# A change to a kernel

A Trainium2 kernel in raw Bass. Each change is traced through the code before it is run; then its result is given, and at the end why.

## The inputs

From the reference program:

~~~python
D_MODEL = 1024
BATCH = 1
SEQ = 512
DEPTH = 1
CHUNK = 64
N_LEFT_CHUNKS = 8
BAND = (N_LEFT_CHUNKS + 1) * CHUNK
D_MIX = D_MODEL
D_ATTN = D_MIX // 2
HEAD_DIM = 64
N_HEADS = D_ATTN // HEAD_DIM
D_POOL = D_MIX - D_ATTN
POOL_WINDOWS = (2, 4, 8, 16)
N_POOL_GROUPS = len(POOL_WINDOWS)
POOL_GROUP_DIM = D_POOL // N_POOL_GROUPS
REL_CLIP = 128
N_REL = 2 * REL_CLIP + 1
D_FF = 2816
D_IN = 3 * D_ATTN + D_POOL
EPS = 1e-6
NEG_INF = -1e30
N_DIFF_HEADS = 4
DIFF_HEAD_DIM = 64
DIFF_V_DIM = 2 * DIFF_HEAD_DIM
DIFF_WIDTH = N_DIFF_HEADS * DIFF_V_DIM
N_MLSTM_HEADS = 4
MLSTM_QK_DIM = 64
MLSTM_V_DIM = 128
MLSTM_WIDTH = N_MLSTM_HEADS * MLSTM_V_DIM
MIX_WIDTH = DIFF_WIDTH + MLSTM_WIDTH
CONV_WIDTH = 4
Q_BLOCK = 128
D_FF_2 = 4 * D_MODEL
ROPE_THETA = 10000.0
IN_WIDTH = sum(IN_SIZES)
IN_OFFSETS = tuple(int(o) for o in np.cumsum(IN_SIZES)[:-1])
CONV_CH = 2 * N_MLSTM_HEADS * MLSTM_QK_DIM
_drawn_inputs = setup_inputs
def setup_inputs(seed=0):
    out = dict(first_inputs(seed))
    for name, value in second_inputs(seed + 1).items():
        if name != "x":
            out[name + "_2"] = value
    return out
def setup_inputs(seed=0):
    import zlib
    import numpy as np
    out = dict(_drawn_inputs(seed))
    spreads = {}
    factors = {'q_norm': 4.405, 'k_norm': 4.821, 'conv_b_2': 8.0, 'b_igate_2': 8.0, 'lambda_k2_2': 6.17}
    for name, (base, spread) in spreads.items():
        noise = np.random.default_rng([zlib.crc32(name.encode()), seed]).standard_normal(out[name].shape)
        drawn = base * np.exp(spread * noise) if base else spread * noise
        out[name] = __import__('jax').numpy.asarray(drawn.astype(out[name].dtype))
    for name, factor in factors.items():
        out[name] = (out[name] * factor).astype(out[name].dtype)
    return out
~~~

## The kernel

This version passes the check below. Parts that the changes do not touch are left out, as marked.

~~~python
from contextlib import ExitStack
import numpy as np
import concourse.bass as bass
from concourse import mybir
ALU = mybir.AluOpType
ACT = mybir.ActivationFunctionType
F32 = mybir.dt.float32
F32R = mybir.dt.float32r
P = 128
S = 512
TT = S // P
D = 1024
DT = D // P
EPS = 1e-6
BIG = 1e30
N_REL, REL_ROW = 257, 384
# ... lines 17 to 20 left out
DH = 4
# ... lines 22 to 27 left out
RING = 4
# ... lines 29 to 81 left out
HID, NHID = numbered([("f1_up0", HALF), ("f1_up1", FT - HALF), ("f2_up0", HALF), ("f2_up1", FT - HALF),
                      ("f3_up0", HALF), ("f3_up1", HALF)])
GEN, _ = numbered([("f1", 8), ("m1", 8), ("f2", 8), ("m2", 8), ("f3", 32)])
X_NEW, _ = numbered([("input", 8), ("f2", 8), ("post", 4)])
X_ORDER = (0, 1, 6, 7, 3, 2, 4, 5)
X_TURNED, _ = numbered([("input", 8), ("m2", 8)])
TOKEN_SQ, _ = numbered([("input", 4), ("mix", 8), ("x", 4), ("out", 8)])
TOKEN_STD, _ = numbered([("mix", 4), ("out", 4)])
F3_ORDER = (0, 4, 1, 5, 2, 6, 3, 7)
SQ, _ = numbered([("m1", 8), ("f2", 8), ("m2", 16)])
SPREAD, _ = numbered([("f1", 1), ("m1", 1), ("f2", 1), ("m2", 1)])
NORM = {n: i for i, n in enumerate(["m1", "f2", "m2"])}
GAINS = ["ffn1_norm", "mix_norm", "ffn2_norm", "final_norm", "norm_mix_pre_2", "norm_mlp_pre_2"]
def build(nc, t):
    with ExitStack() as ctx:
        def sb(name, shape, dt=F32, stack=ctx):
            return stack.enter_context(nc.sbuf_tensor(name, shape, dt))
        def sem(name):
            return ctx.enter_context(nc.semaphore(name))
        with ExitStack() as s:
            x = sb("x", [P, DT, S], F32, s)
        x_low = sb("x_low", [P, DT, S], F32R)
        part = []
# ... lines 105 to 111 stand in the diff
            with ExitStack() as s:
                w_raw.append(sb(f"w_raw{r}", [P, 1024], F32, s))
            w_low.append(sb(f"w_low{r}", [P, 1024], F32R))
        w_high = [sb(f"w_high{r}", [P, 1024], F32R) for r in range(RING)]
        const = sb("const", [P, C_ALL])
        gains = sb("gains", [P, len(GAINS), DT])
        ones_r = sb("ones_r", [P, P], F32R)
        rstd = sb("rstd", [P, S])
        sq = sb("sq", [P, 2, S])
        sq_sum = sb("sq_sum", [P, 2, S])
        std_col = sb("std_col", [P, 2 * TT])
        r_col = sb("r_col", [P, 4 * TT])
        eps_col = sb("eps_col", [P, 1])
        head_std = sb("head_std", [P, TT * 2 * HEADS])
        head_rstd = sb("head_rstd", [P, TT * 2 * HEADS])
        mix_ss = sb("mix_ss", [P, 2, TT])
        mix_std = sb("mix_std", [P, TT])
        mix_r = sb("mix_r", [P, TT])
        pre_ss = sb("pre_ss", [P, TT])
        pre_q = sb("pre_q", [P, 2, TT])
        out_ss = sb("out_ss", [P, 2, TT])
        out_std = sb("out_std", [P, TT])
# ... lines 134 to 204 left out
        x_tok = over[2][:, 0:8, :].rearrange("p a b -> p (a b)").rearrange("p (t d) -> p t d", t=TT)
        qk_raw = over[2][:, 8:16, :]
        by_token = lambda a: a.rearrange("p a b -> p (a b)").rearrange("p (t d) -> p t d", t=TT)
        mixed = by_token(over[2][:, 0:8, :])
        x_turn = by_token(over[2][:, 8:16, :])
# ... lines 210 to 215 left out
        def turn_bank(t, n):
            return bank[(2, 4, 6, 4)[t] + n // 4][:, n % 4 * P:(n % 4 + 1) * P]
        def f3_half(t, c):
            return over[1][:, (12 if c else 4) + t, :]
        def f3_out(t, c):
            return over[1][:, (8 if c else 0) + t, :]
        def f3_in(k):
            return (part[1][:, k, :], part[1][:, 8 + k, :]) if k < 4 else (f3_rest[:, k - 4, :], f3_rest[:, k, :])
        def out2_bank(c, t):
            return bank[(6, 7, 1, 0)[t] if c else t]
        def f3_bank(c, t):
            return bank[(RES["f3_dn0"] + t) % BANKS if c else 4 + t]
        o_diff = over[1][:, 4:8, :]
        mqk_raw = x[:, 0:4, :]
        gate_o = x[:, 0:4, :]
        mv_raw = x[:, 4:8, :]
        plain = over[2][:, 8:13, :].rearrange("p a b -> p (a b)").rearrange("p (b n) -> p b n", n=P)
        def pool_bank(j):
            return bank[3 + j]
        def plain_unit(c, q):
            first, step = (15 - 5 * q, 6) if c else (q + 1, 5)
            return plain[:, first:first + step * q + 1:step, :]
# ... lines 238 to 243 stand in the diff
        def num_bank(h, j):
            return (6, 7, 1)[(2 * h + j // 2) % 3]
        bank = [ctx.enter_context(nc.psum_tensor(f"bank{i}", [P, S], F32)) for i in range(8)]
        landed = [sem(f"landed{r}") for r in range(RING)]
        x_in = [sem(f"x_in{c}") for c in range(4)]
        ident_in, const_in = sem("ident_in"), sem("const_in")
        small_in, rel_in = sem("small_in"), sem("rel_in")
        bias_in = [sem(f"bias_in{n}") for n in range(4)]
        rel_padded, rel_stored, rel_repeated, bias_cleared = sem("rel_padded"), sem("rel_stored"), sem("rel_repeated"), sem("bias_cleared")
        consts_made, small_made = sem("consts_made"), sem("small_made")
        w_hi, w_lo, w_used = sem("w_hi"), sem("w_lo"), sem("w_used")
        acc_ready, acc_free = sem("acc_ready"), sem("acc_free")
        x_new, xt_hi, xt_lo = sem("x_new"), sem("xt_hi"), sem("xt_lo")
        sq_ready, sq_added = sem("sq_ready"), sem("sq_added")
        stat_ready, std_ready, rcol_ready, recip_ready = sem("stat_ready"), sem("std_ready"), sem("rcol_ready"), sem("recip_ready")
        bc_ready, rstd_ready = sem("bc_ready"), sem("rstd_ready")
        z_ready, s_ready, t_ready, hid_hi, hid_done = sem("z_ready"), sem("s_ready"), sem("t_ready"), sem("hid_hi"), sem("hid_done")
        ev_hi = sem("ev_hi")
        v1 = sem("dve_step")
        pool_step = sem("pool_step")
        gate_in, gain_in, lam_made, lam_summed = sem("gate_in"), sem("gain_in"), sem("lam_products_ready"), sem("lam_summed")
        pads_zero = sem("pads_zero")
# ... lines 266 to 348 left out
        out_stored, x_spilled, y_final = sem("out_stored"), sem("x_spilled"), sem("out_part_ready")
# ... lines 350 to 355 left out
            "qk_full_ready"))
        h_turned, h_rows_hi, h_rows_lo = sem("head_rstd_turned"), sem("head_rows_hi"), sem("head_rows_lo")
        e_rturned, e_rows_hi, e_rows_lo = sem("d_rstd_turned"), sem("d_rows_hi"), sem("d_rows_lo")
        select_made, select4_made = sem("head_select_made"), sem("select4_made")
        a_score, a_biased, a_exp, a_turned, a_thi, a_tlo, a_weighed, a_ohi, a_olo = (sem(n) for n in (
            "scores_ready", "scores_biased", "exp_ready", "probs_turned", "turned_hi",
            "turned_lo", "values_weighed", "head_out_hi", "head_out_lo"))
        a_recip, a_spread, a_spread_out, a_normed = sem("sums_inverted"), sem("inverses_spread"), sem("inverses_copied"), sem("head_out_normed")
        far_copied = sem("far_copied")
        pool_done, pd_hi, pd_lo = sem("pooled"), sem("pooled_hi"), sem("pooled_lo")
        x_scaled = sem("x_scaled")
        g_abs, g_exp, g_ln, g_rows, g_turn, g_cols = (sem(n) for n in (
            "gate_abs", "gate_exp", "gate_ln", "gate_rows_ready", "gate_turned", "gate_cols_ready"))
        rope_in_sem = sem("rope_tables_in")
        rows_filled = sem("rows_filled")
        tables_scaled = sem("rope_tables_scaled")
        r_perm, r_cos = [sem("rope_swapped0"), sem("rope_swapped1")], sem("rope_cos_ready")
        r_full = sem("rope_ready")
        e_score, e_biased, e_exp, e_prob, e_turned, e_kept, e_out, e_sq, e_copied, e_stat, e_var, e_std, e_rec, e_bc, e_full, e_hi, e_lo = (
            sem("d_" + n) for n in ("scores_ready", "scores_masked", "exp_ready", "probs_ready", "probs_turned",
                                    "turned_kept", "out_ready", "sq_ready", "out_copied", "stat_added",
                                    "variance_ready", "std_ready", "rstd_ready", "bc_ready", "normed", "normed_hi", "normed_lo"))
# ... lines 378 to 383 stand in the diff
                                    "normed", "normed_hi", "normed_lo"))
        block = ctx.enter_context(nc.Block())
        @block.sync
        def _(sp):
            sp.dma_start(const[:, 0:P], t["const"][:, 0:P]).then_inc(ident_in, 16)
            for c in range(4):
                cols = slice(2 * P * c, 2 * P * (c + 1))
                sp.dma_start(x_tok[:, :, cols], t["x"][0].rearrange("(t p) d -> p t d", p=P)[:, :, cols]).then_inc(x_in[c], 16)
                if c == 0:
                    fetch(sp, 0, w_dram["ffn1_w_gate"][:, :, 0:P])
            fetch(sp, 1, w_dram["ffn1_w_up"][:, :, 0:P])
            sp_up(sp, "f1_up0", ("ffn1_w_gate", "ffn1_w_up"), 0, HALF)
            sp_down(sp, "f1_dn0", "ffn1_w_down", 0, HALF)
            sp_up(sp, "f1_up1", ("ffn1_w_gate", "ffn1_w_up"), HALF, FT - HALF)
            sp_down(sp, "f1_dn1", "ffn1_w_down", HALF, FT - HALF)
            sp_cols(sp, "qk", "w_in", 8, 0)
            sp_rows(sp, "v", "w_in", S * 2)
            for j in range(4):
                fetch(sp, BLK["u"] + j, w_dram["w_in"][:, :, 3 * S + (3 - j) * P:3 * S + (4 - j) * P])
            fetch(sp, BLK["poolw"], t["pool_w"][0].rearrange("g c d -> c g d"))
            sp_cols(sp, "out1", "w_out", 8, 0)
            sp.wait_ge(qk_full_ready, 8)
# ... lines 406 to 416 left out
            def swap_halves(i):
                sp.wait_ge(acc_free, RES["dqk"] + i + 1)
                if i >= 2:
                    sp.wait_ge(r_full, i - 1)
# ... lines 421 to 432 left out
            def row(name):
                src = t[name][0].copy()
                return bass.AP(src.tensor, src.offset, [[0, P], [1, D]])
            sp.wait_ge(r_full, 8)
# ... lines 437 to 439 left out
            sp.wait_ge(e_biased, 8 * DH)
# ... lines 441 to 456 left out
        def _(act):
            def load(dst, src):
                SMALL.append(1)
# ... lines 460 to 478 left out
            def load_smalls(n):
# ... lines 480 to 484 left out
                if n == 1:
                    act.wait_ge(rel_stored, 16)
                    one = rel_pad_dram[0:1, 0:1].copy()
                    act.dma_start(rel_rep_dram, bass.AP(one.tensor, one.offset, [[0, P], [1, HEADS * REL_ROW]])).then_inc(rel_repeated, 16)
            def split_hi(b, it=None, step=0):
# ... lines 490 to 500 left out
                for piece in block_parts(b, it):
                    last = act.copy(piece(w_high[b % RING]), piece(w_raw[b % RING]))
                last.then_inc(w_hi, 1)
# ... lines 504 to 518 left out
            def norm_copy(name, dst, extra=0):
                act.wait_ge(bc_ready, SPREAD[name] + 1 + extra)
                act.copy(dst[:], bank[5][:]).then_inc(rstd_ready, 1)
            def up(name, dst, gated, head=None):
                per = 2 if gated else 4
                tiles = FT - HALF if (gated and name.endswith("1")) else HALF
                def turn(it):
                    for j in range(per):
# ... lines 527 to 547 left out
                        act.copy(dst[:, bass.ds(idx, 1), :] if it is not None else dst[:, idx, :],
# ... lines 549 to 583 left out
            def ffn(f, hid):
# ... lines 585 to 587 left out
                def each(n):
                    if f == 1 and n == 0:
                        act.wait_ge(small_in, 16 * len(SMALL))
                        act.wait_ge(const_in, 16)
                        act.copy(ones_r[:], CI(C_ONES)).then_inc(ev_hi, 1)
# ... lines 593 to 603 left out
            def bias_load(h):
                if h >= 4:
                    act.wait_ge(a_biased, 2 * TT * (h // 2 - 1))
                for row0, width in ((0, 192), (64, 256)):
                    at = REL_ROW * h + P - 1 - row0
                    first = rel_rep_dram[row0:row0 + 1, at:at + 1].copy()
# ... lines 610 to 617 left out
            for i in range(8):
# ... lines 619 to 621 left out
                if i == 3:
                    act.copy(head_select[:], const[:, C_HROW:C_HROW + 2 * S]).then_inc(select_made, 1)
# ... lines 624 to 633 left out
            act.copy(head_rows[0:2 * HEADS, :], bank[5][0:2 * HEADS, :]).then_inc(h_rows_hi, 1)
# ... lines 635 to 643 left out
            def a_turned_even(w):
# ... lines 645 to 648 left out
                act.copy(plain_unit(0, q), bank[6][:, 0:(q + 1) * P].rearrange("p (k n) -> p k n", n=P)).then_inc(a_thi, 1)
            def d_keep_turned(w):
# ... lines 651 to 654 left out
                act.copy(plain_unit(h % 2, q),
                         bank[6 + w % 2][:, 0:(q + 1) * P].rearrange("p (k n) -> p k n", n=P)).then_inc(e_kept, 1)
            def pooled_hi(j):
                act.wait_ge(pool_done, j + 1)
                act.copy(part[1][:, 4 + j, :], u_pad[:, 3 - j, PAD:]).then_inc(pd_hi, 1)
            def a_spread_copy(p):
# ... lines 661 to 663 left out
                act.copy(a_bc[:, p % 2, :], bank[2][:]).then_inc(a_spread_out, 1)
            def a_pair_hi(p):
                act.wait_ge(a_normed, p + 1)
                act.copy(part[1][:, p, :], a_full[:, p % 2, :]).then_inc(a_ohi, 1)
# ... lines 668 to 703 left out
            def x_copy(g):
                t_, half = divmod(g, 2)
                act.wait_ge(x_turned, X_TURNED["m2"] + g + 1)
                act.activation(x_turn[:, t_, half * S:(half + 1) * S], bank[4 + half][:], ACT.Identity,
                               scale=r_col[:, t_:t_ + 1]).then_inc(x_kept, 1)
                if half:
                    act.wait_ge(x_kept, g + 1)
                    act.dma_start(x_spill[:, t_, :], x_turn[:, t_, :]).then_inc(x_spilled, 16)
            act.wait_ge(x_new, X_NEW["f2"] + DT)
            split_hi(BLK["gate"] + AHEAD)
            split_hi(BLK["dqk"] + AHEAD)
            act.copy(select4[:], const[:, C_SEL4:C_SEL4 + TT * P]).then_inc(select4_made, 1)
            norm_std("m2")
            act.wait_ge(rcol_ready, 1)
            act.activation(std_col[:, TT:2 * TT], r_col[:, 3 * TT:4 * TT], ACT.Sqrt, scale=1.0 / D, bias=eps_col[:]).then_inc(std_ready, 1)
            norm_copy("m2", rstd)
            act.wait_ge(acc_free, RES["gate"] + 1)
            act.activation(scan[:, 2, :], scan[:, 1, :], ACT.Abs, bias=gate_b[0:MH, 1:2]).then_inc(g_abs, 1)
            act.wait_ge(g_abs, 1)
            act.activation(scan[:, 2, 0:S], scan[:, 2, 0:S], ACT.Exp, scale=-1.0).then_inc(g_exp, 1)
            act.wait_ge(g_exp, 1)
            act.activation(scan[:, 2, 0:S], scan[:, 2, 0:S], ACT.Ln, bias=1.0).then_inc(g_ln, 1)
            def rope_in(i):
                act.wait_ge(acc_ready, RES["dqk"] + i + 1)
                if i >= 4:
# ... lines 729 to 747 stand in the diff
                               scale=r_col[:, TT + i:TT + i + 1]).then_inc(acc_free, 1)
            def d_expo(u):
                n = (u // 2 % TT + 1) * P
                act.wait_ge(e_biased, u + 1)
                if u >= 6:
                    act.wait_ge(e_turned, u // 2 - 2)
                act.activation(d_p[:, u % 6, 0:n], d_s[:, u % 2, 0:n], ACT.Exp, scale=-1.0,
                               bias=d_min[:, u:u + 1], accum_out=d_sum[:, u:u + 1]).then_inc(e_exp, 1)
            def d_square(h):
                act.wait_ge(e_out, h + 1)
                if h >= 2:
                    act.wait_ge(e_stat, h - 1)
                act.activation(sq[:, h % 2, :], bank[h % 2][:], ACT.Square).then_inc(e_sq, 1)
                act.copy(o_diff[:, h, :], bank[h % 2][:]).then_inc(e_copied, 1)
            def value_raw(k):
                act.wait_ge(acc_ready, RES["mv"] + k + 1)
                act.activation(mv_raw[:, k, :], bank[3][:], ACT.Identity, scale=r_col[:, TT + k:TT + k + 1]).then_inc(acc_free, 1)
            def m_expo(u):
                h, k = divmod(u, TT)
                act.wait_ge(m_diag, h + 1)
                if u >= 3:
                    act.wait_ge(m_prod, u - 2)
                last = act.activation(m_e[:, u % 3, 0:P], m_dm[:, h % 2, k, :], ACT.Exp, bias=a_col[:, k, h:h + 1])
                if k < TT - 1:
                    last = act.activation(m_e[:, u % 3, P:S - k * P], bank[0][:, (k + 1) * P:], ACT.Exp, bias=a_col[:, k, h:h + 1])
                last.then_inc(m_exp, 1)
            def conv_hi(i):
                act.wait_ge(c_act, i + 1)
                act.wait_ge(e_score, 8 * (i + 1))
                act.activation(part[1][:, 8 + i, :], c_acc[:, i, :], ACT.Copy, scale=0.0625 if i < 2 else 0.5).then_inc(c_hi, 1)
            def value_copy(k):
                if k == 0:
                    act.wait_ge(e_out, DH)
                act.wait_ge(acc_free, RES["mv"] + k + 1)
                act.copy(mv_plain[:, k, :, 0:P], mv_raw[:, k, :].rearrange("p (h c) -> p h c", h=MH)).then_inc(mv_ready, 1)
            act.wait_ge(x_spilled, 16 * TT)
            for w in range(4 * DH + 8):
# ... lines 785 to 788 left out
                if w < 4 * DH:
# ... lines 790 to 793 left out
                if 2 <= w < 4 * DH + 2:
# ... lines 795 to 823 left out
            def d_normed_hi(h):
                act.wait_ge(e_full, h + 1)
                act.copy(part[1][:, 4 + h, :], d_full[:, h % 2, :]).then_inc(e_hi, 1)
            for u in range(MH * TT + 5):
# ... lines 828 to 831 left out
                if u == 1:
                    act.wait_ge(e_var, 1)
                    act.activation(head_std[:, 0:TT * DH], head_std[:, 0:TT * DH], ACT.Sqrt).then_inc(e_std, 1)
                if u == 4:
                    act.wait_ge(e_rturned, 1)
                    act.copy(rstd_rows[0:DH, :], bank[2][0:DH, :]).then_inc(e_rows_hi, 1)
# ... lines 838 to 924 left out
        def _(dve):
# ... lines 926 to 930 left out
            def split_lo(b, it=None, step=0):
# ... lines 932 to 937 left out
                for piece in block_parts(b, it):
                    last = dve.tensor_tensor(piece(w_low[b % RING]), piece(w_raw[b % RING]), piece(w_high[b % RING]).bitcast(F32),
                                             ALU.subtract)
                last.then_inc(w_lo, 1)
# ... lines 942 to 944 left out
            def residual_lo(gen, n, g, dst):
                dve.wait_ge(xt_hi, GEN[gen] + n + 1)
                dve.scalar_tensor_tensor(dst[:, 8 + n, :], x[:, n, :], gains[:, g, n:n + 1], dst[:, n, :].bitcast(F32),
                                         ALU.mult, ALU.subtract).then_inc(xt_lo, 1)
# ... lines 949 to 956 left out
            def up(name, dst, gated, head=None):
                per = 2 if gated else 4
                tiles = FT - HALF if (gated and name.endswith("1")) else HALF
                def turn(it):
                    for j in range(per):
# ... lines 962 to 988 left out
                        dve.tensor_tensor(low_of(dst, place, idx, it), ff_t[:, j % 2, :], place.bitcast(F32), ALU.subtract).then_inc(hid_done, 1)
# ... lines 990 to 1012 left out
            for n in range(DT):
                dve.wait_ge(xt_hi, GEN["f1"] + n + 1)
                dve.scalar_tensor_tensor(part[0][:, 8 + n, :], x_bank(n)[:], gains[:, 0, n:n + 1], part[0][:, n, :].bitcast(F32),
                                         ALU.mult, ALU.subtract).then_inc(xt_lo, 1)
# ... lines 1017 to 1024 left out
            def pad_rows():
# ... lines 1026 to 1030 left out
                last = rel_rows[:, N_REL - 1:N_REL].copy()
                backwards = bass.AP(last.tensor, last.offset, [list(last.ap[0]), [-1, N_REL]])
                dve.tensor_scalar(rel_back[:, REL_ROW - N_REL:], backwards, far[:], -1.0, ALU.subtract, ALU.mult).then_inc(rel_padded, 1)
# ... lines 1034 to 1037 left out
            def small_products():
                dve.wait_ge(small_in, 16 * len(SMALL))
                for i in range(2):
                    last = dve.tensor_tensor(lam_pr[0:64, i:i + 1], lam_in[0:64, 2 * i:2 * i + 1],
                                             lam_in[0:64, 2 * i + 1:2 * i + 2], ALU.mult)
                last.then_inc(lam_made, 1)
# ... lines 1044 to 1046 left out
            def lam_finish():
                dve.wait_ge(ev_hi, 3)
                link(dve.tensor_tensor(neg_lam[:], lam_ex[:, 1:2], lam_ex[:, 0:1], ALU.subtract))
# ... lines 1050 to 1085 left out
            dve.tensor_tensor(head_rows[32:32 + 2 * HEADS, :], bank[5][0:2 * HEADS, :], head_rows[0:2 * HEADS, :].bitcast(F32),
                              ALU.subtract).then_inc(h_rows_lo, 1)
            for i in range(8):
# ... lines 1089 to 1091 left out
                dve.scalar_tensor_tensor(over[1][:, i, :], qk_raw[:, i, :], qk_gain[:, i // 4:i // 4 + 1],
                                         bank[6 + i % 2][:], ALU.mult, ALU.mult).then_inc(qk_full_ready, 1)
            for i in range(TT):
                acc = result(RES["v"] + i)
                dve.tensor_scalar(over[2][:, i, :], acc[:], r_col[:, i:i + 1], None, ALU.mult).then_inc(acc_free, 1)
# ... lines 1097 to 1123 left out
            def a_pair_lo(p):
                dve.wait_ge(a_ohi, p + 1)
                dve.tensor_tensor(part[1][:, 8 + p, :], a_full[:, p % 2, :], part[1][:, p, :].bitcast(F32), ALU.subtract).then_inc(a_olo, 1)
            def pooled_lo(j):
                dve.wait_ge(pd_hi, j + 1)
                dve.tensor_tensor(part[1][:, 12 + j, :], u_pad[:, 3 - j, PAD:], part[1][:, 4 + j, :].bitcast(F32),
                                  ALU.subtract).then_inc(pd_lo, 1)
# ... lines 1131 to 1154 left out
            def pool_out_lo(j):
# ... lines 1156 to 1158 left out
                dve.scalar_tensor_tensor(part[1][:, 12 + j, :], pool_bank(j)[:], pool_gain[:, g:g + 1], part[1][:, 4 + j, :].bitcast(F32),
                                         ALU.mult, ALU.subtract).then_inc(acc_free, 1)
# ... lines 1161 to 1199 left out
            def gate_rows(part_):
                if part_ == 0:
                    dve.wait_ge(g_ln, 1)
                    dve.wait_ge(rows_filled, 1)
                    link(dve.tensor_tensor(logf, logf, scan[:, 2, :], ALU.subtract))
                    link(dve.tensor_tensor_scan(f_sum, logf, const[0:MH, C_SEL4:C_SEL4 + S], 0.0, ALU.add, ALU.min))
                if part_ == 1:
                    link(dve.scalar_tensor_tensor(a_row, i_raw, gate_b[0:MH, 0:1], f_sum, ALU.add, ALU.subtract))
                    link(dve.tensor_tensor_scan(m_row, a_row, a_row, 0.0, ALU.max, ALU.max))
                if part_ == 2:
                    link(dve.tensor_scalar(max_rows[0:MH, :], m_row, -1.0, None, ALU.mult))
                    link(dve.scalar_tensor_tensor(max_rows[32:32 + MH, :], m_row, -1.0, max_rows[0:MH, :].bitcast(F32), ALU.mult, ALU.subtract))
                if part_ == 3:
                    dve.tensor_tensor(f_sum, f_sum, m_row, ALU.add).then_inc(g_rows, 1)
            dve.wait_ge(rope_in_sem, 16)
            tables = const[:, C_COS:C_COS + 2 * S].rearrange("p (a n) -> p a n", a=2)
            dve.tensor_tensor(tables, tables, rstd[:].rearrange("p (a n) -> p a n", a=1).broadcast_to([P, 2, S]),
                              ALU.mult).then_inc(tables_scaled, 1)
            dve.wait_ge(tables_scaled, 1)
            def rope_sum(i):
                dve.wait_ge(r_perm[i % 2], 64 * (i // 2 + 1))
                link(dve.tensor_tensor(rope_w[:, i % 2, :], rope_w[:, i % 2, :], const[:, C_SIN:C_SIN + S], ALU.mult))
                dve.wait_ge(r_cos, i + 1)
                dve.tensor_tensor(over[1][:, i, :], rope_c[:, i % 2, :], rope_w[:, i % 2, :], ALU.add).then_inc(r_full, 1)
            for i in range(8):
                if i > 0:
                    split_lo(BLK["dqk"] + i + AHEAD)
                if i >= 2:
# ... lines 1228 to 1240 stand in the diff
                n = (u // 2 % TT + 1) * P
                dve.wait_ge(e_score, u + 1)
                if u >= 2:
                    dve.wait_ge(e_exp, u - 1)
                dve.tensor_tensor_reduce(out=d_s[:, u % 2, 0:n], in0=bank[4 + u % 2][:, 0:n],
                                         in1=d_mask[:, S - n:S], scale=1.0, scalar=3e38, op0=ALU.add,
                                         op1=ALU.min, accum_out=d_min[:, u:u + 1]).then_inc(e_biased, 1)
            def d_combine(w):
                n = (w % TT + 1) * P
                p0, p1 = d_p[:, 2 * w % 6, 0:n], d_p[:, 2 * w % 6 + 1, 0:n]
                dve.wait_ge(e_exp, 2 * w + 2)
                link(dve.reciprocal(d_rec[:, w:w + 1], d_sum[:, 2 * w + 1:2 * w + 2]))
                link(dve.scalar_tensor_tensor(d_lam[:, w % 16:w % 16 + 1], d_sum[:, 2 * w:2 * w + 1], neg_lam[:], d_rec[:, w:w + 1],
                                              ALU.mult, ALU.mult))
                dve.scalar_tensor_tensor(p0, p1, d_lam[:, w % 16:w % 16 + 1], p0, ALU.mult, ALU.add).then_inc(e_prob, 1)
            def convolve(i):
                o, y = c_acc[:, i, :], mqk_raw[:, i, :]
                link(dve.tensor_scalar(o, y, conv_w[:, CONV - 1, i:i + 1], conv_b[:, i:i + 1], ALU.mult, ALU.add))
                for back in range(1, CONV):
                    ins = dve.scalar_tensor_tensor(o[:, back:], y[:, 0:S - back], conv_w[:, CONV - 1 - back, i:i + 1], o[:, back:], ALU.mult, ALU.add)
                    if back < CONV - 1:
                        link(ins)
# ... lines 1263 to 1283 left out
            def conv_lo(i):
                dve.wait_ge(c_hi, i + 1)
                dve.scalar_tensor_tensor(part[1][:, i, :], c_acc[:, i, :], 0.0625 if i < 2 else 0.5,
                                         part[1][:, 8 + i, :].bitcast(F32), ALU.mult, ALU.subtract).then_inc(c_lo, 1)
            dve.wait_ge(x_turned, X_TURNED["m2"] + 2 * TT)
            for w in range(4 * DH + 8):
                if w < 4 * DH:
# ... lines 1291 to 1294 left out
                if 1 <= w <= 4 * DH:
# ... lines 1296 to 1314 left out
            dve.wait_ge(e_out, DH)
# ... lines 1316 to 1322 left out
            def d_normed_lo(h):
                dve.wait_ge(e_hi, h + 1)
                dve.tensor_tensor(part[1][:, 12 + h, :], d_full[:, h % 2, :], part[1][:, 4 + h, :].bitcast(F32),
                                  ALU.subtract).then_inc(e_lo, 1)
            for u in range(MH * TT + 4):
# ... lines 1328 to 1335 left out
                if u == 1:
                    dve.wait_ge(e_stat, DH)
                    first = d_sum[:].rearrange("p (h q c) -> p q h c", h=DH, c=2)[:, :, :, 0]
                    by_token = lambda a: a[:, 0:TT * DH].rearrange("p (q h) -> p q h", h=DH)
                    link(dve.scalar_tensor_tensor(by_token(head_rstd), first, EPS, first, ALU.mult, ALU.mult))
                    dve.scalar_tensor_tensor(head_std[:, 0:TT * DH], bank[2][:, 0:TT * DH], 1.0 / P, head_rstd[:, 0:TT * DH],
                                             ALU.mult, ALU.add).then_inc(e_var, 1)
                if u == 2:
                    dve.wait_ge(e_std, 1)
                    dve.reciprocal(head_rstd[:, 0:TT * DH], head_std[:, 0:TT * DH]).then_inc(e_rec, 1)
                if u == 5:
                    dve.wait_ge(e_rows_hi, 1)
                    dve.tensor_tensor(rstd_rows[32:32 + MH, :], bank[2][0:MH, :], rstd_rows[0:MH, :].bitcast(F32), ALU.subtract).then_inc(e_rows_lo, 1)
# ... lines 1349 to 1381 left out
            def m_gated_lo(h):
                dve.wait_ge(m_hi, h + 1)
                dve.scalar_tensor_tensor(part[0][:, 8 + h, :], m_full[:, h % 2, :], mlstm_gain[:, h:h + 1],
                                         part[0][:, h, :].bitcast(F32), ALU.mult, ALU.subtract).then_inc(m_lo, 1)
# ... lines 1386 to 1407 left out
            def mix_lo(t_):
                for i, n in enumerate(F3_ORDER):
                    dve.wait_ge(xt_hi, GEN["f3"] + DT * t_ + i + 1)
                    dve.scalar_tensor_tensor(f3_in(n)[1][:, t_ * P:(t_ + 1) * P], turn_bank(t_, n),
                                             gains[:, 5, n:n + 1], f3_in(n)[0][:, t_ * P:(t_ + 1) * P].bitcast(F32),
                                             ALU.mult, ALU.subtract).then_inc(xt_lo, 1)
# ... lines 1414 to 1474 left out
        def _(pool):
# ... lines 1476 to 1492 left out
            sum_squares("m1")
            for j in range(4):
                g = 3 - j
                pool.wait_ge(acc_free, RES["u"] + j + 1)
                pool.wait_ge(pads_zero, 1)
                src = u_pad[:, g, :]
                for k in range(g + 1):
                    dst = win[:, k % 2, :]
                    link(pool.tensor_tensor(dst[:, PAD:], src[:, PAD:], src[:, PAD - 2 ** k:PAD - 2 ** k + S], ALU.add))
                    src = dst
                link(pool.tensor_tensor(src[:, PAD:2 * PAD], src[:, PAD:2 * PAD], const[:, C_POOL + 16 * g:C_POOL + 16 * (g + 1)], ALU.mult))
                link(pool.tensor_scalar(src[:, PAD:], src[:, PAD:], 0.5 ** (g + 1), None, ALU.mult))
                pool.tensor_tensor(u_pad[:, g, PAD:], src[:, PAD:], u_pad[:, g, PAD:], ALU.subtract).then_inc(pool_done, 1)
                pool.wait_ge(pool_done, j + 1)
            sum_squares("f2")
            pool.wait_ge(stat_ready, NORM["m2"])
            for n in range(DT):
                for which in range(2):
                    add_square(SQ["m2"] + 2 * n + which, which, n == 0)
            pool.wait_ge(tables_scaled, 1)
            for i in range(8):
                pool.wait_ge(acc_free, RES["dqk"] + i + 1)
# ... lines 1515 to 1520 stand in the diff
                return part[region][:, k, :], part[region][:, 8 + k, :]
            def finish(mm):
                mm.then_inc(acc_ready, 1)
            def norm_stat(name, sums=1):
                pe.wait_ge(sq_added, SQ[name] + DT * sums)
                for s_ in range(sums):
                    for i in range(TT):
                        mm = pe.matmul(bank[4][:, s_ * TT + i:s_ * TT + i + 1], sq_sum[:, s_, i * P:(i + 1) * P],
                                       const[:, C_ONES:C_ONES + 1], start=True, stop=True)
                mm.then_inc(stat_ready, 1)
            def norm_spread(name):
                n = SPREAD[name]
                col = TT if name == "m2" else 0
                pe.wait_ge(recip_ready, n + 1)
                if n > 0:
                    pe.wait_ge(rstd_ready, n)
                else:
                    pe.wait_ge(x_new, X_NEW["input"] + X_ORDER.index(3) + 1)
                for i in range(TT):
                    mm = pe.matmul(bank[5][:, i * P:(i + 1) * P], r_col[:, col + i:col + i + 1].broadcast_to([P, P]), CI(C_IDENT),
                                   start=True, stop=True)
                mm.then_inc(bc_ready, 1)
# ... lines 1543 to 1613 left out
            def values(name, region, after=None):
                for j in range(4):
# ... lines 1616 to 1618 left out
                    for kk in range(2):
                        k = 2 * j + kk
                        x_hi, x_lo = parts(region, k)
# ... lines 1622 to 1650 left out
            def ffn(f, region, hid):
                src = lambda k: parts(region, k)
# ... lines 1653 to 1692 left out
            def side_steps(name, first, last, src, out=3):
                for step in range(first, last):
# ... lines 1695 to 1705 left out
            def a_scores(w):
                p, q = divmod(w, TT)
                n = (q + 1) * P
                for c in range(2):
# ... lines 1710 to 1713 left out
                    rows_ = slice(64 * c, 64 * c + 64)
                    pe.matmul(bank[4 + c][:, 0:n], over[1][rows_, p, q * P:(q + 1) * P], over[1][rows_, 4 + p, 0:n],
                              start=True, stop=True).then_inc(a_score, 1)
            def a_weigh(p, k):
# ... lines 1718 to 1722 left out
                for c in range(2):
                    pe.matmul(bank[p % 2][64 * c:64 * (c + 1), k * P:], over[2][:, k, P * p + 64 * c:P * p + 64 * (c + 1)],
                              plain_keys(c, k), start=k == 0, stop=k == TT - 1).then_inc(a_weighed, 1)
            def a_weigh_cols(p, q0, q1):
# ... lines 1727 to 1730 left out
                for k in range(q1):
                    for c in range(2):
                        mm = pe.matmul(bank[p % 2][64 * c:64 * (c + 1), max(k, q0) * P:q1 * P],
                                       over[2][:, k, P * p + 64 * c:P * p + 64 * (c + 1)], plain_keys(c, k, max(k, q0), q1),
# ... lines 1735 to 1779 left out
            def d_weigh(h, k):
# ... lines 1781 to 1784 left out
                mm = pe.matmul(bank[h % 2][:, k * P:], over[2][:, k, P * h:P * (h + 1)], plain_keys(h % 2, k), start=k == 0, stop=k == TT - 1)
# ... lines 1786 to 1829 left out
                    pe.wait_ge(x_new, X_NEW["f2"] + DT)
                    pe.wait_ge(rstd_ready, SPREAD["m2"] + 1)
                if g >= 2:
                    pe.wait_ge(x_kept, g - 1)
                for j in range(4):
                    mm = pe.transpose(bank[4 + half][:, j * P:(j + 1) * P], x[:, 4 * half + j, t_ * P:(t_ + 1) * P], CI(C_IDENT))
                mm.then_inc(x_turned, 1)
            def after_dqk(i):
                if i >= 2:
                    turn_x(i - 2)
            columns("dqk", 8, x_in2, after_dqk, need=lambda k: norm_spread("m2") if k == 6 else None)
            def after_dv(j):
                if j < 2:
                    turn_x(6 + j)
                if j == 2:
                    pe.wait_ge(g_rows, 1)
                    pe.wait_ge(x_kept, 2 * TT)
                    for row, place in ((2, 0), (1, TT)):
                        for i in range(TT):
                            mm = pe.transpose(bank[5][:, (place + i) * MH:(place + i + 1) * MH], scan[:, row, i * P:(i + 1) * P],
                                              const[0:MH, C_IDENT:C_IDENT + MH])
                    mm.then_inc(g_turn, 1)
            values("dv", 0, after_dv)
# ... lines 1853 to 1863 stand in the diff
                                   start=True, stop=True)
                return mm
            def spread4(dst, h, rows):
                return pe.matmul(dst[:], select4[:, P * h:P * (h + 1)], rows[:], start=True, stop=True)
            def d_stat(h):
                pe.wait_ge(e_sq, h + 1)
                head_sums(bank[2], h, sq[:, h % 2, :]).then_inc(e_stat, 1)
            def m_spread_max(h):
                if h == 0:
                    pe.wait_ge(e_copied, 3)
                else:
                    pe.wait_ge(m_exp, TT * h)
                spread4(bank[0], h, max_rows).then_inc(m_bc, 1)
            def m_scores(u):
                h, k = divmod(u, TT)
                rows_ = slice(64 * (h % 2), 64 * (h % 2) + 64)
                qt, kt = h // 2, 2 + h // 2
                if u == 0:
                    pe.wait_ge(e_biased, 8 * DH)
                    pe.wait_ge(c_lo, 3)
                if u == 2 * TT:
                    pe.wait_ge(c_lo, 4)
                if u >= 2:
                    pe.wait_ge(m_prod, u - 1)
                split3(pe, bank[4 + u % 2][:, 0:S - k * P], part[1][rows_, 8 + kt, k * P:(k + 1) * P], part[1][rows_, kt, k * P:(k + 1) * P],
                       part[1][rows_, 8 + qt, k * P:], part[1][rows_, qt, k * P:], True, True).then_inc(m_score, 1)
            def m_values(u):
# ... lines 1891 to 1894 left out
                if j % 2 == 0:
                    half = 2 * h + j // 2
                    if half == 2:
                        pe.wait_ge(e_copied, DH)
                    if half >= 3:
                        pe.wait_ge(m_ncp, half - 2)
                out = bank[num_bank(h, j)][:, j % 2 * MV:(j % 2 + 1) * MV]
                for k in range(j + 1):
                    cols = slice((j - k) * P, (j - k + 1) * P)
                    mm = pe.matmul(out, weight_of(TT * h + k)[:, cols], mv_plain[:, k, h, :], start=(k == 0), stop=(k == j))
                mm.then_inc(m_pv, 1)
            def side_values(name, first, last, region):
                for step in range(first, last):
                    i, k = divmod(step, DT)
                    j, kk = divmod(k, 2)
                    if k == 0:
                        pe.wait_ge(acc_free, RES[name] + i)
                    if i == 0 and kk == 0:
                        block_ready(pe, BLK[name] + j)
                    hi, lo = w_tiles(BLK[name] + j, S)
                    x_hi, x_lo = parts(region, k)
                    mm = split3(pe, bank[3][:], x_hi[:, i * P:(i + 1) * P], x_lo[:, i * P:(i + 1) * P], hi[:, kk, :], lo[:, kk, :],
                                k == 0, k == DT - 1, (i == 0 and k == 0) or (i == TT - 1 and kk == 0 and j > 0))
                    if k == DT - 1:
                        finish(mm)
            fill = [4 * w for w in range(10)] + [38, 40, 44, 48, 52, 56, 58, 60, 62, 64, 64, 64, 64, 64, 64]
            def d_fill(w):
# ... lines 1922 to 1928 stand in the diff
                    d_scores(2 * w)
                    d_scores(2 * w + 1)
                    if w == 0:
                        pe.wait_ge(acc_free, RES["dv"] + TT)
                    if w % 2 == 1:
                        d_fill(w)
                if 7 <= w < 4 * DH + 7:
                    d_weigh(*divmod(w - 7, TT))
                if 2 <= w < 4 * DH + 2:
                    d_turn(w - 2)
                if w % 2 == 0 or w >= 4 * DH:
                    d_fill(w)
                if w >= 12 and (w - 12) % TT == 0:
                    d_stat((w - 12) // TT)
                if w == 20:
                    m_spread_max(0)
            for u in range(MH * TT + 2):
                if u < MH * TT:
                    if u % TT == TT - 1 and u // TT + 1 < MH:
                        m_spread_max(u // TT + 1)
                    m_scores(u)
                    if u == 1:
                        d_stat(DH - 1)
                    if u == 4:
                        turn_rstd(bank[2], DH, e_rec, e_rturned)
# ... lines 1954 to 1979 left out
            def out2_step(c, t_, k, new):
                hi, lo = w_tiles(BLK["out2"] + 4 * c + k // 2, S)
                m_hi, m_lo_ = mix2(k)
                cols = slice(t_ * P, (t_ + 1) * P)
# ... lines 1984 to 2006 left out
            pe.wait_ge(e_full, DH)
# ... lines 2008 to 2038 left out
            def up_half(q, half, x_ready):
                hi, lo = w_tiles(BLK["f3_up0"] + q)
                out = bank[(RES["f3_up0"] + q) % BANKS]
                cols = slice(2 * P * half, 2 * P * (half + 1))
# ... lines 2043 to 2058 left out
            def token_step(name, c, t_, k, new):
                hi, lo = w_tiles(BLK[name] + 8 * c + k // 2, S)
                cols = slice(t_ * P, (t_ + 1) * P)
# ... lines 2062 to 2065 left out
            def token_down(name, c, hid, last):
                for k in range(last):
# ... lines 2068 to 2110 left out
~~~

## The check

Each version is built for the chip and then run in the instruction-level simulator with its race detector on. The run must end, and the outputs must be finite and agree with the reference within bounds. A version can fail by a data race, a semaphore race, a deadlock, NaN or inf, wrong values, a read of memory that it has not written, or a refusal by the build. The simulator fills memory that was never written with NaN and refuses most reads of bytes that still belong to an earlier tile.

## Change 1, to the kernel above

~~~diff
--- before.py
+++ after.py
@@ -105,7 +105,7 @@
         over = []
         for r in range(3):
             with ExitStack() as s:
-                over.append(sb(f"region{r}_f32", [P, 16, S], F32, s))
+                over.append(sb(f"region{r}_f32", [P, 16 if r < 2 else 18, S], F32, s))
             part.append(sb(f"region{r}", [P, 16 if r < 2 else 18, S], F32R))
         w_raw, w_low = [], []
         for r in range(RING):
@@ -238,6 +238,19 @@
         def plain_keys(c, k, q0=None, q1=TT):
             first = (5 * (3 - k) if c else 6 * k + 1) - k
             return plain[:, first + (k if q0 is None else q0):first + q1, :].rearrange("p b n -> p (b n)")
+        def d_place(table, h, c):
+            region, slot = table[h][c]
+            return (x_low if region == 0 else part[region])[:, slot, :]
+        D_QUERY = (((1, 8), (1, 9)), ((1, 12), (1, 13)), ((2, 4), (2, 17)), ((1, 14), (1, 15)))
+        D_KEY = (((1, 10), (1, 11)), ((0, 4), (0, 5)), ((1, 4), (1, 5)), ((1, 2), (1, 3)))
+        D_KEY_LOW = (((2, 5), (2, 6)), ((2, 7), (2, 16)), ((2, 13), (2, 14)), ((2, 15), (1, 6)))
+        def d_query(h, c):
+            return d_place(D_QUERY, h, c)
+        def d_key(h, c):
+            return d_place(D_KEY, h, c)
+        def d_key_low(h, c):
+            return d_place(D_KEY_LOW, h, c)
+        HOME, OTHER = (slice(0, 64), slice(64, 128)), (slice(64, 128), slice(0, 64))
         mv_plain = over[2][:].rearrange("p a b -> p (a b)")[:, 0:TT * MH * MV].rearrange("p (k h c) -> p k h c", k=TT, h=MH)
         def weight_of(u):
             return over[2][:, 8 + u % WSLOTS, 0:S - u % TT * P]
@@ -378,6 +391,8 @@
         c_sum, c_tanh, c_act, c_hi, c_lo, mo_tanh = (sem(n) for n in (
             "conv_ready", "conv_tanh", "conv_silu", "conv_hi", "conv_lo", "gate_o_tanh"))
         mv_ready = sem("mv_ready")
+        e_query_hi, e_query_lo, e_key_hi, e_key_lo, e_padded = (sem("d_" + n) for n in (
+            "query_hi", "query_lo", "key_hi", "key_lo", "key_pads_zero"))
         m_bc, m_score, m_diag, m_exp, m_prod, m_pv, m_floor, m_nsq, m_ncp, m_var, m_std, m_scaled, m_turned, m_norm, m_hi, m_lo = (
             sem("m_" + n) for n in ("rows_spread", "scores_ready", "diag_ready", "exp_ready", "weights_ready", "values_added", "floor_ready", "num_sq_ready",
                                     "num_copied", "variance_ready", "std_ready", "num_scaled", "num_turned",
@@ -729,19 +744,38 @@
                     act.wait_ge(r_full, i - 3)
                 act.activation(rope_y[:, i % 4, :], bank[(RES["dqk"] + i) % BANKS][:], ACT.Copy,
                                scale=-0.125 if i < 4 else 1.0).then_inc(acc_free, 1)
+            def d_query_hi(h):
+                act.wait_ge(r_full, h + 1)
+                for c in range(2):
+                    last = act.copy(d_query(h, c)[HOME[c], :], over[1][HOME[c], h, :])
+                last.then_inc(e_query_hi, 1)
+            def d_key_hi(h):
+                act.wait_ge(r_full, 5 + h)
+                if h == 2:
+                    act.wait_ge(e_key_lo, 2)
+                if h == 3:
+                    act.wait_ge(e_query_lo, DH)
+                for c in range(2):
+                    act.copy(d_key(h, c)[HOME[c], :], over[1][HOME[c], 4 + h, :])
+                    last = act.copy(d_key(h, c)[OTHER[c], :], over[1][HOME[c], 4 + h, :])
+                last.then_inc(e_key_hi, 1)
             for i in range(8):
                 if i > 0:
                     split_hi(BLK["dqk"] + i + AHEAD)
                 rope_in(i)
                 if i >= 3:
                     x_copy(i - 3)
+                if i >= 4:
+                    d_query_hi(i - 4)
             for i in range(6, 8):
                 x_copy(i - 1)
                 if i == 7:
                     x_copy(7)
                 split_hi(BLK["dv"] + i - 6 + AHEAD)
+                d_key_hi(i - 6)
             for i in range(2, 4):
                 split_hi(BLK["dv"] + i + AHEAD)
+                d_key_hi(i)
             for i in range(TT):
                 act.wait_ge(acc_ready, RES["dv"] + i + 1)
                 act.activation(over[2][:, i, :], bank[(RES["dv"] + i) % BANKS][:], ACT.Identity,
@@ -1228,13 +1262,33 @@
                     rope_sum(i - 2)
                 if i >= 2:
                     gate_rows(i - 2)
+            def d_query_lo(h):
+                dve.wait_ge(e_query_hi, h + 1)
+                for c in range(2):
+                    last = dve.tensor_tensor(d_query(h, c)[OTHER[c], :], over[1][HOME[c], h, :],
+                                             d_query(h, c)[HOME[c], :].bitcast(F32), ALU.subtract)
+                last.then_inc(e_query_lo, 1)
+            def d_key_lo(h):
+                dve.wait_ge(e_key_hi, h + 1)
+                if h == 2:
+                    dve.wait_ge(x_spilled, 16 * TT)
+                for c in range(2):
+                    last = dve.tensor_tensor(d_key_low(h, c)[HOME[c], :], over[1][HOME[c], 4 + h, :],
+                                             d_key(h, c)[HOME[c], :].bitcast(F32), ALU.subtract)
+                last.then_inc(e_key_lo, 1)
             for i in range(6, 8):
                 rope_sum(i)
+                d_query_lo(2 * (i - 6))
+                d_query_lo(2 * (i - 6) + 1)
                 split_lo(BLK["dv"] + i - 6 + AHEAD)
+            d_key_lo(0)
+            d_key_lo(1)
             split_lo(BLK["dv"] + 2 + AHEAD)
             dve.wait_ge(g_turn, 1)
             dve.tensor_copy(gate_col[:].rearrange("p r t h -> p (r t h)"), bank[5][:, 0:2 * TT * MH]).then_inc(g_cols, 1)
+            d_key_lo(2)
             split_lo(BLK["dv"] + 3 + AHEAD)
+            d_key_lo(3)
             link(dve.memset(d_mask[:, 0:S - P], 0.0))
             link(dve.tensor_copy(d_mask[:, S - P:], CI(C_CAUSAL)))
             def d_min_of(u):
@@ -1515,6 +1569,16 @@
                 if i >= 2:
                     pool.wait_ge(r_full, i - 1)
                 pool.tensor_tensor(rope_c[:, i % 2, :], rope_y[:, i % 4, :], const[:, C_COS:C_COS + S], ALU.mult).then_inc(r_cos, 1)
+            pool.wait_ge(r_cos, 8)
+            for h in range(DH):
+                if h == 2:
+                    pool.wait_ge(x_spilled, 16 * TT)
+                if h == 3:
+                    pool.wait_ge(e_key_lo, 3)
+                for c in range(2):
+                    if h or c:
+                        pool.wait_ge(e_padded, 2 * h + c)
+                    pool.memset(d_key_low(h, c)[OTHER[c], :].bitcast(F32), 0.0).then_inc(e_padded, 1)
         @block.tensor
         def _(pe):
             def parts(region, k):
@@ -1853,11 +1917,16 @@
             def d_scores(u):
                 w, c = divmod(u, 2)
                 h, q = divmod(w, TT)
-                n, rows_ = (q + 1) * P, slice(64 * c, 64 * c + 64)
+                n = (q + 1) * P
+                if q == 0 and c == 0:
+                    pe.wait_ge(e_query_lo, h + 1)
+                    pe.wait_ge(e_key_lo, h + 1)
+                    pe.wait_ge(e_padded, 2 * h + 2)
                 if u >= 2:
                     pe.wait_ge(e_biased, u - 1)
-                pe.matmul(bank[4 + u % 2][:, 0:n], over[1][rows_, h, q * P:(q + 1) * P], over[1][rows_, 4 + h, 0:n],
-                          start=True, stop=True).then_inc(e_score, 1)
+                out, queries = bank[4 + u % 2][:, 0:n], d_query(h, c)[:, q * P:(q + 1) * P]
+                pe.matmul(out, queries, d_key(h, c)[:, 0:n], start=True, stop=False)
+                pe.matmul(out, queries, d_key_low(h, c)[:, 0:n], start=False, stop=True).then_inc(e_score, 1)
             def head_sums(dst, h, squares):
                 for t_ in range(TT):
                     mm = pe.matmul(dst[:, MH * t_ + h:MH * t_ + h + 1], squares[:, t_ * P:(t_ + 1) * P], const[:, C_ONES:C_ONES + 1],
@@ -1922,7 +1991,6 @@
                 a, b = fill[w], fill[w + 1]
                 side_steps("mqk", min(a, 32), min(b, 32), x_in2)
                 side_values("mv", max(a, 32) - 32, max(b, 32) - 32, 0)
-            pe.wait_ge(r_full, 8)
             pe.wait_ge(g_cols, 1)
             for w in range(4 * DH + 8):
                 if w < 4 * DH:
~~~

### Trace

**Step 1. The diff, in order.**
- `over[2]` grows from 16 to 18 slots, the size `part[2]` already has.
- `d_place`, `D_QUERY`, `D_KEY` and `D_KEY_LOW` name slots in `x_low`, `part[1]` and `part[2]`. `HOME` and `OTHER` are the two partition halves.
- Five semaphores are added: `e_query_hi`, `e_query_lo`, `e_key_hi`, `e_key_lo`, `e_padded`.
- ACT: `d_query_hi(0..3)` runs at i = 4..7, and `d_key_hi(0..3)` runs in the next two loops.
- DVE: `d_query_lo(0..3)` and `d_key_lo(0..3)` are added among the splits.
- Pool: eight memsets of half slots.
- PE: `d_scores` becomes two F32R matmuls over 128 partitions, and the wait on `r_full` 8 goes.

**Step 2. Space.** `over[2]` is entered on a stack that closes before `part[2]` is allocated, so the peak stays at `part[2]`'s 18 slots. `mv_plain` flattens `over[2]` and then slices from 0, so it keeps its addresses. Nothing grows.

**Step 3. Arithmetic.** A query tile holds q_hi in HOME and `q - q_hi` in OTHER. The key tile holds k_hi in both halves. The first matmul gives q_hi·k_hi + q_lo·k_hi. The low tile holds k_lo in HOME and zero in OTHER, which gives q_hi·k_lo. Only q_lo·k_lo is missing, and that is tiny. `start=True, stop=False` followed by `start=False, stop=True` on the same columns is a proper group: the first sets the bits of columns 0:n and the second adds. The sum stays within one bank, n ≤ 512.

**Step 4. Operands.** ACT copies partitions 0:64 to 64:128. The printed `head_rows[32:...]` write also moves its start partition. In each DVE subtract both SBUF inputs start at HOME[c], so they share a quadrant and the hang described by the Trainium skill's VectorE page does not arise. Pool writes SBUF only. All tiles are F32R on both matmul sides; the zeros go in through a bitcast, and zero is exact in any format.

**Step 5. Are all bytes written before the first score?** For h=0, PE waits for `e_query_lo` 1, which follows `e_query_hi` 1; for `e_key_lo` 1, which follows `e_key_hi` 1; and for `e_padded` 2, both memsets. For h=3 it waits for 4, 4 and 8. The `r_full` chain is inside: `d_key_hi(3)` waits for 8. The removed wait is covered per head. Pool waits for its own previous count before each memset, so `e_padded` is met by one set of increments only.

**Step 6. Does anything wait in a circle?** ACT at i=4 needs `r_full` 1, which `rope_in(4)` needs already. At i=7 `d_query_hi(3)` needs `r_full` 4, which DVE gives at its i=5 through `rope_sum(3)`. That needs `r_perm` and `r_cos` for 3 and no later ACT work. DVE's `d_key_lo(1)` needs `e_key_hi` 2, behind `x_copy(7)`, which needs `turn_x(7)` after dv block 0. DVE has issued `split_lo(BLK["dv"] + 1 + AHEAD)` before it, so PE has that block. `d_key_hi(2)` needs `e_key_lo` 2, issued before DVE's next split. `d_key_lo(2)` sits after `g_turn`, which needs dv block 1, split just before. All x_spill DMAs are issued by `x_copy(7)`, so `x_spilled` 64 arrives. No cycle appears.

**Step 7. Raw slots overwritten in region 1.** Keys of h=2 go to slots 4 and 5, the raw keys 0 and 1. `d_key_hi(2)` waits for `e_key_lo` 2, and those subtracts read the slots last. Keys of h=3 go to slots 2 and 3, raw queries, after `e_query_lo` 4. Low key (1,6) overwrites raw key 2. DVE's own read is earlier in its strict FIFO, ACT's read precedes `e_key_hi` 3, and Pool waits for `e_key_lo` 3. These close.

**Step 8. `x_low` slots 4 and 5, keys of h=1.** They alias x. `d_key_hi(1)` follows `x_copy(7)`, whose wait means all eight transposes have read x. The next writer is `value_raw(0)`, after `acc_ready` of mv 0. With `fill[10]=38, fill[11]=40`, that finish is issued at w=10, and h=1's scores end at w=7. PE matmuls complete in order, so this holds.

**Step 9. Region 2.** `x_turn` covers 8:16. Slots 13, 14 and 15 are written after `x_spilled` 64, by DVE (h=2, and h=3 behind it) and by Pool. `plain` is 8:13 and disjoint. dv values are 0..3. `mv_plain` reaches into slot 4, where query (2,4) lives until w=11, but waits for `e_out` 4. Where `rope_y`, `rope_w`, `rope_c`, `d_s`, `d_p` and `c_acc` lie is in omitted lines.

**Step 10. Later writers of region 1, high side.** `conv_hi(i)` writes slot 8+i after `e_score` 8(i+1). Slots 8..11 belong to h=0, whose last score is count 8. All four are covered.

**Step 11. `o_diff`.** `d_square(0)` copies into slot 4 after `e_out` 1, from `d_weigh(0,3)` at w=10. Slot 4 holds h=2's c=0 key, still read at u=22 (w=11). Is there an order? `e_out` alone gives none. If ACT issues `d_square(0)` after `d_expo(22)`, then `e_biased` 23 covers it. PE needs `e_sq` 1 only at `d_stat(0)`, w=12, after scores 24 and 25, so such a place exists. The call is in omitted lines. Slots 5 and 6 are copied after w=14 and w=18, past their readers.

**Step 12. `conv_lo(2)`.** It writes `part[1][:, 2, :]` after `c_hi` 3, which rests on `e_score` 24. Slot 2 now holds h=3's c=0 key, read by scores up to u=30, count 31. The explicit wait is seven short. It is safe only if DVE issues it after the bias step of u=30, at about w=15 or later. The consumer, `m_scores(0)`, needs `c_lo` 3 only after the w loop, so a late place fits; the call is omitted too. `conv_lo(3)` rests on `e_score` 32 and is covered; slots 0 and 1 hold only raw queries already read.

**Step 13. Banks.** Score banks 4 and 5 were read by `x_copy` and, bank 5, by `gate_col`. PE waits for `x_kept` 8 and `g_cols` 1 before the first score. Reuse goes by `e_biased`, as printed.

**Step 14. Weighing.** The printed waits give complete data, right sums and no cycle. Two accesses lean on ACT or DVE program order that is not printed: `o_diff` slot 4, and above all `conv_lo(2)` on slot 2. The riskiest is `conv_lo(2)`; the line that could close it is `dve.wait_ge(e_score, u + 1)` for u=30, if issued first. Should it not be, a data race would be the first failure. The careful slot waits elsewhere and the room for a late call tip the forecast towards a pass, with a race as the main alternative.

Verdict before the run: it passes the check (chance of passing: 62 in 100).

### Result

The version failed with a data race.

~~~text
RaceCondition: Single-core race (core 0)
WRITE(region1) without proper synchronization with prior op READ(region1_f32) which is DVE instruction #637, but this WRITE is only synchronized with DVE instructions through #633.
Prior Instruction I-3679 : DVE TensorTensor out=[dt.float32r@region2_set+596992:[[9216, 64], [1, 512]]] in=[dt.float32@region1_f32_set+527360:[[8192, 64], [1, 512]], dt.float32@region1_set+526848:[[8192, 64], [1, 512]]] op=AluOpType.subtract  update:S[d_key_lo]++1
Current Instruction I-3684 : DVE TensorTensor out=[dt.float32r@region1_set+527360:[[8192, 64], [1, 512]]] in=[dt.float32@region1_f32_set+527872:[[8192, 64], [1, 512]], dt.float32@region1_set+525824:[[8192, 64], [1, 512]]] op=AluOpType.subtract  update:S[d_key_lo]++1
~~~

## Trying a fix

Both instructions are DVE's. Less 64 rows of 8192, offset 527360 is slot 6: #637, `d_key_lo(2)` for c=1, reads raw key 2 there. The current subtract, `d_key_lo(3)` for c=1, writes its low key to (1, 6). It is ordered only through #633; `e_key_hi` 4 does not include #637, and queue order does not count. The `D_KEY_LOW` entry set this off. DVE must wait for its own `e_key_lo` 3, which keeps the slot.
Two printed reuses have the same kind of gap: `conv_lo(2)` overwrites slot 2 after `e_score` 24, while scores need it to 31; `o_diff` takes slot 4 after `e_out` 1, while u=22 may read it. Moving keys closes both without relying on left-out call places; slot 0 then needs `e_query_lo` 1.

~~~diff
--- before.py
+++ after.py
@@ -243,5 +243,5 @@
             return (x_low if region == 0 else part[region])[:, slot, :]
         D_QUERY = (((1, 8), (1, 9)), ((1, 12), (1, 13)), ((2, 4), (2, 17)), ((1, 14), (1, 15)))
-        D_KEY = (((1, 10), (1, 11)), ((0, 4), (0, 5)), ((1, 4), (1, 5)), ((1, 2), (1, 3)))
+        D_KEY = (((1, 10), (1, 0)), ((0, 4), (0, 5)), ((1, 2), (1, 5)), ((1, 11), (1, 3)))
         D_KEY_LOW = (((2, 5), (2, 6)), ((2, 7), (2, 16)), ((2, 13), (2, 14)), ((2, 15), (1, 6)))
         def d_query(h, c):
@@ -752,4 +752,6 @@
             def d_key_hi(h):
                 act.wait_ge(r_full, 5 + h)
+                if h == 0:
+                    act.wait_ge(e_query_lo, 1)
                 if h == 2:
                     act.wait_ge(e_key_lo, 2)
@@ -1271,4 +1273,6 @@
             def d_key_lo(h):
                 dve.wait_ge(e_key_hi, h + 1)
+                if h == 3:
+                    dve.wait_ge(e_key_lo, 3)
                 if h == 2:
                     dve.wait_ge(x_spilled, 16 * TT)
~~~

`e_key_lo` 3 completes #637 before slot 6 is written, and its producer is earlier on DVE, so no cycle arises. Slot 2 now ends with head 2 at `e_score` 24, slot 5 before `e_out` 2, slot 0 at `e_score` 8, and slot 11 by 32. `e_query_lo` 1 needs no later ACT work. No space is added. The main risk is a left-out overlay of scratch buffers on the new slots in regions 1 or 2. Chance of passing: 77 in 100.

The patched version passed the check.

The run confirms that the patched version passes the check (it was not run on a chip). The wait on `e_key_lo` 3 cures the reported race. The key moves and the wait on `e_query_lo` 1 were not tested alone. "Two printed reuses have the same kind of gap" was a guess, and the kind differs: each would lie between PE's reads and a write of DVE or ACT, not inside one queue. Left-out call places may order both, so this may be more order than needed, holding `d_key_hi(0)` behind `d_query_lo(0)`.

## Why change 1 failed

The message shows the rule at work: the checker wants a wait or an explicit drain between two conflicting accesses of one DVE queue. Before the change no low key existed and nothing printed wrote raw key 2's slot between `rope_sum(6)` and the scores.

A chip would most likely not be harmed. The Trainium skill's TensorE page calls the VectorE queue strict FIFO, and its VectorE page measures stale data for a read after a write, not for this write after a read (not run).

The trace in hindsight. Step 7 went wrong. It named the exact pair and closed it with "DVE's own read is earlier in its strict FIFO", which took queue order for an edge that the checker counts. The printed code showed the gap: Pool has `pool.wait_ge(e_key_lo, 3)` for the same slot, while `d_key_lo` had no wait on `e_key_lo`. The `link(...)` calls around other DVE pairs were a further hint.

Step 6 says dv block 1 was "split just before"; the printed call splits `BLK["dv"] + 2 + AHEAD`, and the value of `AHEAD` is not printed, so that wording had no basis. Steps 11 and 12 left `o_diff` slot 4 and `conv_lo(2)` open. Neither was the reported failure, though step 14 ranked `conv_lo(2)` as the riskiest. `conv_lo(2)` waits for `c_hi` 3, so ACT issuing `conv_hi(2)` after `d_expo(30)`, which waits for `e_biased` 31, would order it. The patched version moves the keys out of both places, so its pass does not show whether the old places were safe.

To carry over. When a change reuses a slot for a new tile, look for a semaphore wait that covers the last read of the old contents even if the same DVE queue does both; a guard on one engine (here Pool) does not order the other engine that writes the other half of the slot.
